# A change to a kernel

A Trainium2 kernel in raw Bass for eight cores. Each change is traced through the code before it is run; then its result is given, and at the end why.

## The inputs

From the reference program:

~~~python
D_MODEL = 1024
BATCH = 8
SEQ = 4096
DEPTH = 1
CHUNK = 64
Q_BLOCK = 128
MIX_WIDTH = D_MODEL
GLA_WIDTH = MIX_WIDTH // 2
DSA_WIDTH = MIX_WIDTH - GLA_WIDTH
GLA_HEADS = 4
GLA_DV = GLA_WIDTH // GLA_HEADS
GLA_DK = GLA_DV // 2
GLA_QK = GLA_HEADS * GLA_DK
GLA_LOWRANK = 16
GLA_TAU = 16.0
DSA_HEADS = 8
DSA_DH = DSA_WIDTH // DSA_HEADS
IDX_HEADS = 8
IDX_DIM = 64
TOPK_MAX = 256
D_FF = 2816
LN_EPS = 1e-5
RMS_EPS = 1e-6
DEEPNORM_ALPHA = (2.0 * DEPTH) ** 0.25
DEEPNORM_BETA = (8.0 * DEPTH) ** -0.25
IN_SPLITS = (GLA_QK, GLA_QK, GLA_WIDTH, GLA_WIDTH, GLA_LOWRANK,
             DSA_WIDTH, DSA_WIDTH, DSA_WIDTH, IDX_HEADS * IDX_DIM, IDX_DIM, IDX_HEADS)
IN_TOTAL = 2 * GLA_QK + 2 * GLA_WIDTH + GLA_LOWRANK + 3 * DSA_WIDTH + IDX_HEADS * IDX_DIM + IDX_DIM + IDX_HEADS
def setup_inputs(seed: int = 0) -> dict:
    key = jax.random.key(seed)
    ks = jax.random.split(key, 17)
    nrm = lambda k, shape, fan_in, gain=1.0: jax.random.normal(k, shape, jnp.float32) * (gain * fan_in ** -0.5)
    return {
        "x": jax.random.normal(ks[0], (BATCH, SEQ, D_MODEL), jnp.float32),
        "w_in": nrm(ks[1], (DEPTH, D_MODEL, IN_TOTAL), D_MODEL),
        "w_gla_a2": nrm(ks[2], (DEPTH, GLA_LOWRANK, GLA_QK), GLA_LOWRANK),
        "b_gla_a": 0.1 * jax.random.normal(ks[3], (DEPTH, GLA_QK), jnp.float32),
        "gla_norm_g": 1.0 + 0.02 * jax.random.normal(ks[4], (DEPTH, GLA_DV), jnp.float32),
        "w_out": nrm(ks[5], (DEPTH, MIX_WIDTH, D_MODEL), MIX_WIDTH, DEEPNORM_BETA),
        "ffn1_w_gu": nrm(ks[6], (DEPTH, D_MODEL, 2 * D_FF), D_MODEL),
        "ffn1_w_down": nrm(ks[7], (DEPTH, D_FF, D_MODEL), D_FF, DEEPNORM_BETA),
        "ffn2_w_gu": nrm(ks[8], (DEPTH, D_MODEL, 2 * D_FF), D_MODEL),
        "ffn2_w_down": nrm(ks[9], (DEPTH, D_FF, D_MODEL), D_FF, DEEPNORM_BETA),
        "ln1_g": 1.0 + 0.02 * jax.random.normal(ks[10], (DEPTH, D_MODEL), jnp.float32),
        "ln1_b": 0.02 * jax.random.normal(ks[11], (DEPTH, D_MODEL), jnp.float32),
        "ln2_g": 1.0 + 0.02 * jax.random.normal(ks[12], (DEPTH, D_MODEL), jnp.float32),
        "ln2_b": 0.02 * jax.random.normal(ks[13], (DEPTH, D_MODEL), jnp.float32),
        "ln3_g": 1.0 + 0.02 * jax.random.normal(ks[14], (DEPTH, D_MODEL), jnp.float32),
        "ln3_b": 0.02 * jax.random.normal(ks[15], (DEPTH, D_MODEL), jnp.float32),
    }
~~~

## The kernel

This version passes the check below. Parts that the changes do not touch are left out, as marked.

~~~python
from contextlib import ExitStack
import numpy as np
import concourse.bass as bass
import concourse.mybir as mybir
from concourse.alu_op_type import AluOpType as ALU
from concourse.bass_utils import run_bass_kernel_spmd
F32 = mybir.dt.float32
BF16 = mybir.dt.bfloat16
AF = mybir.ActivationFunctionType
AX = mybir.AxisListType
D = 1024
DFF = 2816
NFC = 22
SEQ = 4096
NCORES = 8
STK = 512
ALPHA = 2.0 ** 0.25
C_FFN = 0.25 / ALPHA
C_MIX = 1.0 / ALPHA
EPS_LN = 1e-5 / (ALPHA * ALPHA)
RMS_EPS = 1e-6
C_IDX = (64.0 ** -0.5) * (8.0 ** -0.5)
NEG = -30000.0
KIT = 12
TOPK = 256
RING = 3
NCV = 8
O_G1, O_D1, O_PJ, O_WO, O_G2, O_D2 = 0, 22, 34, 50, 54, 76
NCH = 88
MM_FFN = 22 * 16 + 2 * 88
MM_XT = 8
CF_ID = 0
CF_TRIN = 128
CF_CM = 256
CF_WA2 = 384
CF_BA = 640
CF_GN = 896
CF_P2 = 1024
CF_SEL = 1056
CF_GRP = 1184
CF_LNC = 1188
NCF = 1188 + 32
FILLS = [("ik", 7, 1, 0), ("iq0", 1, 1, 0), ("iq1", 2, 0, 1), ("iq2", 0, 1, 0), ("iq3", 7, 0, 1), ("iw", 1, 0, 1),
# ... lines 44 to 50 left out
FIX = {f[0]: n for n, f in enumerate(FILLS)}
CA = [sum(f[2] for f in FILLS[:n + 1]) for n in range(len(FILLS))]
CV = [sum(f[3] for f in FILLS[:n + 1]) for n in range(len(FILLS))]
TA, TV = CA[-1], CV[-1]
CHUNK_OF = {"ga": 0, "ik": 0, "iq": 1, "iw": 3, "dq": 4, "dk": 6, "gq": 8, "gk": 9, "gv": 10, "gg": 12, "dv": 14}
CHUNK_END = ["ik", "iq1", "iq3", "iw", "dq1", "dq3", "dk1", "dk3", "gq1", "gk1", None, "gv3", None, "gg3", None, "dv3"]
def build(T):
    NST = T // STK
    NQB = T // 128
    nc = bass.Bass("TRN2", target_bir_lowering=False, dynamic_dma_scratch_size=4096)
    x_d = nc.dram_tensor("x", [T, D], F32, kind="ExternalInput").ap()
    ws_d = nc.dram_tensor("ws", [NCH, 128, 2048], F32, kind="ExternalInput").ap()
    cf_d = nc.dram_tensor("cf", [128, NCF], F32, kind="ExternalInput").ap()
    lnp_d = nc.dram_tensor("lnp", [6, 128, D], F32, kind="ExternalInput").ap()
    out_d = nc.dram_tensor("out", [T, D], F32, kind="ExternalOutput").ap()
    wb_d = nc.dram_tensor("wb", [NCH, 128, 2048], BF16, kind="Internal").ap()
    hs_d = nc.dram_tensor("hs", [2, 4, 128, D], F32, kind="Internal").ap()
    es = ExitStack()
    def sb(name, shape, dt):
        return es.enter_context(nc.sbuf_tensor("sb_" + name, shape, dt))
    def sem(name):
        return es.enter_context(nc.semaphore(name))
# ... lines 73 to 77 left out
    xTs = [sb("xT0", [128, 8, STK], BF16), sb("xT1", [128, 8, STK], BF16)]
    aT = sb("aT", [128, NFC, STK], BF16)
    acc = sb("acc", [128, 4096], F32)
    qi = sb("qi", [128, 16, 4, 32], BF16)
    qT = sb("qT", [128, 4, STK], BF16)
    rhb = sb("rhb", [128, 8, 512], BF16)
    gub = sb("gub", [128, 2048], F32)
    gb = sb("gb", [128, 2, D], F32)
    omx = sb("omx", [128, 512], BF16)
    cf = sb("cf", [128, NCF], F32)
    identb = sb("identb", [128, 128], BF16)
    qgbd = sb("qgbd", [128, 2, 4, 256], BF16)
    kvm = sb("kvm", [128, 4096], BF16)
    atp = sb("atp", [128, 2048], BF16)
    gsil = sb("gsil", [128, 4, 512], BF16)
    Sst = sb("Sst", [128, 2, 128], F32)
    Sbt = sb("Sbt", [128, 4, 2, 128], BF16)
    wabs = sb("wabs", [128, 4, 2, 4], F32)
    wsgn = sb("wsgn", [128, 4, 2, 4], F32)
    Ssg = sb("Ssg", [128, 32, 32], BF16)
    small = sb("small", [128, 224], F32)
    kgT = kvm[:, 0:1024].rearrange("p (a t) -> p a t", a=2)
    ktok = kvm[:, 1024:2048].rearrange("p (t f) -> p t f", t=4)
    vg = kvm[:, 2048:4096].rearrange("p (t f) -> p t f", t=4)
    mb = kvm
    ATt = atp[:, :].rearrange("p (t f) -> p t f", t=4)
    PT = atp[:, :].rearrange("p (u f) -> p u f", u=2)
    junk = rhb[:, :, :].rearrange("p a t -> p (a t)")
    seg8 = junk[:, 0:512].bitcast(F32).rearrange("p (g e) -> p g e", g=32)
    th = [gub[:, 0:512], gub[:, 512:1024]]
    uc = [gub[:, 1024:1536], gub[:, 1536:2048]]
    xs = gub[:, :].bitcast(BF16).rearrange("p (t d) -> p t d", t=4)
    gaT = acc[:, 0:512]
    E1 = acc[:, 0:1024].rearrange("p (a t) -> p a t", a=2)
    E2 = acc[:, 1024:2048].rearrange("p (a t) -> p a t", a=2)
    spt = acc[:, 2048:3072].rearrange("p (a f) -> p a f", a=4)
    wgrp = acc[:, 3072:3200].rearrange("p (t h g) -> p t h g", t=4, h=8)
    identf = cf[:, CF_ID:CF_ID + 128]
    trin = cf[:, CF_TRIN:CF_TRIN + 128]
    cmask = cf[:, CF_CM:CF_CM + 128]
    wa2p = cf[:, CF_WA2:CF_WA2 + 256]
    ba_b = cf[:, CF_BA:CF_BA + 256]
    gn = cf[:, CF_GN:CF_GN + 128]
    pow2 = cf[:, CF_P2:CF_P2 + KIT + 1]
    one = cf[:, CF_P2:CF_P2 + 1]
    selm = cf[:, CF_SEL:CF_SEL + 128]
    grpm = cf[:, CF_GRP:CF_GRP + 4]
    lncol = cf[:, CF_LNC:CF_LNC + 32].rearrange("p (k j c) -> p k j c", k=2, j=2)
    def sm(a, b):
        return small[:, a:b]
    lnst, lnmv = sm(0, 48), sm(48, 56).rearrange("p (t j) -> p t j", t=4)
    lnvr, lnrs, lnnm = sm(56, 60), sm(60, 64), sm(64, 68)
    mhalf = sm(68, 84)
    gss, grs = sm(84, 100), sm(100, 116)
    rden = sm(116, 124)
    dlast = sm(124, 140).rearrange("p (b a t) -> p b a t", b=2, a=2)
    tauc = sm(140, 141)
    psum = es.enter_context(nc.psum_tensor("ps", [128, 4096], F32))
    ps = [psum[:, i * 512:(i + 1) * 512] for i in range(8)]
    d_cf = sem("d_cf")
    d_cv = [sem("d_cv%d" % i) for i in range(NCV)]
    d_w = [sem("d_w%d" % i) for i in range(RING)]
    d_xs = sem("d_xs")
    d_ld = [sem("d_ld%d" % i) for i in range(4)]
    d_st = [sem("d_st%d" % i) for i in range(4)]
    d_gb = sem("d_gb")
    p_tr, p_g, p_u, p_dc, p_dn = sem("p_tr"), sem("p_g"), sem("p_u"), sem("p_dc"), sem("p_dn")
    p_pj, p_ph, p_ga, p_gate, p_dec = sem("p_pj"), sem("p_ph"), sem("p_ga"), sem("p_gate"), sem("p_dec")
    p_gA, p_gI, p_go, p_gt = sem("p_gA"), sem("p_gI"), sem("p_go"), sem("p_gt")
    p_sc, p_hs, p_mk, p_lg, p_pv, p_om, p_wo = (sem("p_sc"), sem("p_hs"), sem("p_mk"), sem("p_lg"), sem("p_pv"),
                                                 sem("p_om"), sem("p_wo"))
    a_self = sem("a_self")
    a_xT, a_th, a_uc, a_nrm = sem("a_xT"), sem("a_th"), sem("a_uc"), sem("a_nrm")
    a_pj, a_gg, a_gaT, a_dln, a_dE = sem("a_pj"), sem("a_gg"), sem("a_gaT"), sem("a_dln"), sem("a_dE")
    a_Sb, a_sq, a_gT = sem("a_Sb"), sem("a_sq"), sem("a_gT")
    a_rel, a_acc, a_exp, a_omT = sem("a_rel"), sem("a_acc"), sem("a_exp"), sem("a_omT")
    v_self = sem("v_self")
    v_id, v_xT, v_t, v_res, v_var, v_nmr = sem("v_id"), sem("v_xT"), sem("v_t"), sem("v_res"), sem("v_var"), sem("v_nmr")
    v_pj, v_dadd = sem("v_pj"), sem("v_dadd")
    v_AT, v_Ss, v_gss, v_og = sem("v_AT"), sem("v_Ss"), sem("v_gss"), sem("v_og")
    v_sg, v_rel, v_mask, v_om, v_wo = sem("v_sg"), sem("v_rel"), sem("v_mask"), sem("v_om"), sem("v_wo")
    l_init, l_ln, l_g, l_gs, l_aT, l_rs, l_gp = (sem("l_init"), sem("l_ln"), sem("l_g"), sem("l_gs"), sem("l_aT"),
                                                 sem("l_rs"), sem("l_gp"))
    block = es.enter_context(nc.Block())
    SLOTS = range(-1, NST + 1)
    def has_dsa(s):
        return 0 <= s < NST
    def ffns(s):
        return ([(s - 1, 1)] if s >= 1 else []) + ([(s + 1, 0)] if s + 1 < NST else [])
    FNO, LNO, TRO, LDO, STO, W = {}, {}, {}, {}, {}, []
    for s_ in SLOTS:
        if has_dsa(s_):
            W += [("p", s_, o, O_PJ + o) for o in range(16)]
        if s_ >= 1:
            W += [("w", s_ - 1, o, O_WO + o) for o in range(4)]
            LNO[s_ - 1, 1] = len(LNO)
            TRO["y", s_ - 1] = len(TRO)
            LDO["h", s_ - 1] = len(LDO)
        for s2, k_ in ffns(s_):
            if k_ == 0:
                TRO["x", s2] = len(TRO)
                LDO["x", s2] = len(LDO)
            W += [("f", len(FNO), o, (O_G2 if k_ else O_G1) + o) for o in range(34)]
            FNO[s2, k_] = len(FNO)
            LNO[s2, 2 * k_] = len(LNO)
            if k_ == 0:
# ... lines 184 to 187 left out
    FIRST = {}
    for w_ in W:
        FIRST.setdefault(w_[3], len(FIRST))
    CAST = sorted(FIRST, key=lambda c: FIRST[c])
    WPOS = {w_[:3]: j_ for j_, w_ in enumerate(W)}
    def rows(d, s):
        return d[s * STK:(s + 1) * STK, :].rearrange("(a p) d -> a p d", p=128)
    def n_rel(qb):
        return sum(4 * (q // 4 + 1) for q in range(qb))
    def n_kt(qb):
        return sum(q // 4 + 1 for q in range(qb))
    def n_kb(qb):
        return sum(q + 1 for q in range(qb))
# ... lines 201 to 205 left out
        def slack(t):
            n = (4 * s + t + 2) * 128
            v = 2.8 * (s + 1) + 14 * (n * 1.04e-3 + 0.8) + (12 if t < 0 else 2)
            p = 1.75 * (s + 1) + (0.9 * (4 * s + t + 1) if t >= 0 else 6)
            return max(0, (v - p) / 0.25)
# ... lines 211 to 247 left out
    def events(s):
        ev, at = [], 0
        for n, (s2, k) in enumerate(ffns(s)):
# ... lines 251 to 257 left out
            for dh in range(2):
                ev += [(at + 352 + 88 * (dh + 1), "ev", (s2, k), 4 * dh + t4) for t4 in range(4)]
            at += MM_FFN
            ev += [(at, "st", (s2, k), 0), (at + 24, "rs", (s2, k), 0), (at + 28, "nm", (s2, k), 0),
                   (at + 32, "nr", (s2, k), 0), (at + 40, "gb", (s2, k), 0)]
        return sorted(ev, key=lambda e: e[0])
    def due(s):
        us, ev = units(s), events(s)
        out, at, j = [], 0, 0
        for i, u in enumerate(us):
            at += u[3]
            here = []
            while j < len(ev) and (ev[j][0] <= at or i == len(us) - 1):
                here.append(ev[j][1:])
                j += 1
            out.append(here)
        return out
    def fill_wait(e, s, n):
        if FILLS[n][2]:
            e.wait_ge(a_pj, s * TA + CA[n])
        if FILLS[n][3]:
            e.wait_ge(v_pj, s * TV + CV[n])
    def fill_before(n):
        for m in range(n - 1, -1, -1):
            if FILLS[m][1] == FILLS[n][1]:
                return m
        return None
    def chunk_read(e, j):
        kind, n, o, _c = W[j]
        if kind == "f" and o < O_D1:
            e.wait_ge(p_u, n * NFC + o + 1)
        elif kind == "f":
            d = o - O_D1
# ... lines 291 to 302 left out
    def _(pe):
        half = (slice(0, 64), slice(64, 128))
        def weights(kind, n, o):
            j = WPOS[kind, n, o]
            pe.wait_ge(d_w[j % RING], 16 * (j // RING + 1))
            return ring[:, j % RING, :]
        def turned(kind, s):
            tr = TRO[kind, s]
            if kind == "x":
                pe.wait_ge(d_xs, 16 * (s + 1))
            else:
                pe.wait_ge(a_nrm, 4 * (LNO[s, 0 if kind == "h" else 1] + 1))
            for c in range(8):
                if c >= 4:
                    pe.wait_ge(v_xT if c % 2 else a_xT, 4 * tr + (c - 4) // 2 + 1)
                for t4 in range(4):
                    o = ps[c % 4][:, t4 * 128:(t4 + 1) * 128]
                    if kind == "x":
                        ins = pe.matmul(o, xs[:, t4, c * 128:(c + 1) * 128], identb[:], start=t4 == 0, stop=t4 == 3)
                    else:
                        ins = pe.transpose(o, res[:, t4, c * 128:(c + 1) * 128], identf)
                ins.then_inc(p_tr, 1)
                yield
        def ffn(s, k):
            n = FNO[s, k]
            xT = xTs[s % 2]
            tr = TRO["y" if k else "x", s]
            pe.wait_ge(a_xT, 4 * tr + 4)
            pe.wait_ge(v_xT, 4 * tr + 4)
            for fc in range(NFC):
                f = n * NFC + fc
                wv = weights("f", n, fc).rearrange("p (c f) -> p c f", c=8)
                bg, bu = (0, 2)[fc % 2], (1, 3)[fc % 2]
                if fc >= 2:
                    pe.wait_ge(v_t, f - 1)
                for c in range(8):
                    ins = pe.matmul(ps[bg], wv[:, c, 0:128], xT[:, c, :], start=c == 0, stop=c == 7)
                    if c == 7:
                        ins.then_inc(p_g, 1)
                    yield
                if fc >= 2:
                    pe.wait_ge(a_uc, f - 1)
                for c in range(8):
                    ins = pe.matmul(ps[bu], wv[:, c, 128:256], xT[:, c, :], start=c == 0, stop=c == 7)
                    if c == 7:
                        ins.then_inc(p_u, 1)
                    yield
            pe.wait_ge(v_t, (n + 1) * NFC)
            pe.wait_ge(a_uc, (n + 1) * NFC)
            for dh in range(2):
                for g in range(6):
                    wv = weights("f", n, O_D1 + 6 * dh + g).rearrange("p (i f) -> p i f", i=4)
                    for i in range(min(4, NFC - 4 * g)):
                        fc = 4 * g + i
                        if dh == 0:
                            pe.wait_ge(l_aT, n * NFC + fc + 1)
                        for t4 in range(4):
                            if dh == 1 and fc == 0:
                                pe.wait_ge(v_res, 8 * n + t4 + 1)
                            ins = pe.matmul(ps[t4], aT[:, fc, t4 * 128:(t4 + 1) * 128], wv[:, i, :],
                                            start=fc == 0, stop=fc == NFC - 1)
                            if fc == NFC - 1:
                                ins.then_inc(p_dn, 1)
                            elif i == 3 and t4 == 3:
                                ins.then_inc(p_dc, 1)
                            yield
        def stream(s):
            for s2, k in ffns(s):
                if k == 0:
                    if s2 >= 2:
                        pe.wait_ge(v_res, 8 * FNO[s2 - 2, 1] + 8)
                    yield from turned("x", s2)
                yield from ffn(s2, k)
        def projection(s):
            xT = xTs[s % 2]
            tr = TRO["h", s]
            pe.wait_ge(a_xT, 4 * tr + 4)
            pe.wait_ge(v_xT, 4 * tr + 4)
            if s:
                pe.wait_ge(v_om, 4 * s)
                pe.wait_ge(a_omT, 4 * s)
            wv = weights("p", s, 0).rearrange("p (c f) -> p c f", c=8)
            for c in range(8):
                ins = pe.matmul(ps[0], wv[:, c, 0:128], xT[:, c, :], start=c == 0, stop=c == 7)
            ins.then_inc(p_ga, 1)
            for n in range(len(FILLS)):
# ... lines 389 to 407 left out
                elif kind == "iw":
                    wv = weights("p", s, CHUNK_OF[kind]).rearrange("p (c f) -> p c f", c=8)
                    for t4 in range(4):
                        for c in range(8):
                            ins = pe.matmul(ps[bank][:, t4 * 8:t4 * 8 + 8], xT[:, c, t4 * 128:(t4 + 1) * 128],
                                            wv[:, c, 0:8], start=t4 == 0 and c == 0, stop=t4 == 3 and c == 7)
                elif kind in ("gv", "gg", "dv"):
                    if name[2] != "0":
                        continue
                    for i in range(2):
                        wv = weights("p", s, CHUNK_OF[kind] + i).rearrange("p (c f) -> p c f", c=8)
                        for t4 in range(4):
# ... lines 420 to 423 left out
                            for c in range(8):
                                ins = pe.matmul(ps[b4][:, i * 256:(i + 1) * 256], xT[:, c, t4 * 128:(t4 + 1) * 128],
                                                wv[:, c, :], start=i == 0 and c == 0, stop=i == 1 and c == 7)
                            if i == 1:
# ... lines 428 to 431 left out
                else:
                    p = int(name[2]) if len(name) > 2 else 1
                    wv = weights("p", s, CHUNK_OF[kind] + p // 2).rearrange("p (c f) -> p c f", c=8)
                    for c in range(8):
                        ins = pe.matmul(ps[bank], wv[:, c, p % 2 * 128:(p % 2 + 1) * 128], xT[:, c, :],
                                        start=c == 0, stop=c == 7)
                ins.then_inc(p_pj, 1)
# ... lines 439 to 454 left out
        def gla(s, kind, i):
            if kind == "gA":
                pe.wait_ge(a_acc, n_kt(4 * s + 1))
            for t4 in range(4) if kind != "gO" else (i,):
# ... lines 459 to 471 left out
                elif kind == "gO":
# ... lines 473 to 475 left out
                    else:
                        pe.wait_ge(l_init, 1)
                    for h in range(4):
                        hsl = slice(h * 128, (h + 1) * 128)
# ... lines 480 to 489 left out
        def select(s, t4, b):
            qb = 4 * s + t4
            N = (qb + 1) * 128
            nb = 2 * (s + 1)
            c0, k0 = n_rel(qb), n_kt(qb)
            def cols(b):
                return min(512, N - b // 2 * 512)
# ... lines 497 to 524 left out
        def add_mask(u, r, bank):
            return pe.matmul(ps[bank].rearrange("p (h q) -> p h q", h=4)[:, :, half[r]],
                             mb[half[r], u * 128:(u + 1) * 128],
                             identb[half[r], half[r]].unsqueeze(1).to_broadcast([64, 4, 64]),
                             start=False, stop=r != bank % 2)
        def pv(s, t4, u):
            qb = 4 * s + t4
            pe.wait_ge(a_exp, n_kb(qb) + u + 1)
            for h in range(8):
                c = h % 2 * 512 + h // 2 * 128
                ins = pe.matmul(ps[6 + h // 4][:, h % 4 * 65:(h % 4 + 1) * 65], PT[:, u % 2, c:c + 128],
                                Vc[:, u, h * 65:(h + 1) * 65], start=u == 0 and h % 4 == 0,
                                stop=u == qb and h % 4 == 3)
            ins.then_inc(p_pv, 1)
# ... lines 539 to 560 left out
        def om(s, t4):
            qb = 4 * s + t4
            pe.wait_ge(v_om, qb + 1)
            for i in range(4):
                ins = pe.matmul(ps[4][:, i * 128:(i + 1) * 128], omx[:, i * 128:(i + 1) * 128], identb[:],
                                start=i == 0, stop=i == 3)
            ins.then_inc(p_om, 1)
        def wout(s):
            xT = xTs[s % 2]
            pe.wait_ge(a_gT, 4 * s + 4)
            pe.wait_ge(a_omT, 4 * s + 4)
            pe.wait_ge(v_om, 4 * s + 4)
            if s == NST - 1 and s >= 1:
                pe.wait_ge(v_res, 8 * FNO[s - 1, 1] + 8)
            for j in range(4):
                wv = weights("w", s, j).rearrange("p (c f) -> p c f", c=8)
                for t4 in range(4):
# ... lines 578 to 580 left out
                    for c in range(8):
                        ins = pe.matmul(ps[n % 8][:, 0:256], xT[:, c, t4 * 128:(t4 + 1) * 128], wv[:, c, :],
                                        start=c == 0, stop=c == 7)
                    ins.then_inc(p_wo, 1)
            pe.wait_ge(v_wo, 16 * s + 16)
        pe.wait_ge(d_cf, 16)
        pe.wait_ge(v_id, 1)
        for s in SLOTS:
            if has_dsa(s):
# ... lines 590 to 614 left out
    def _(act):
        def turned(kind, s, c):
            tr = TRO[kind, s]
            act.wait_ge(p_tr, 8 * tr + c + 1)
            dst = xTs[s % 2][:, c, :]
            if kind == "x":
                act.activation(dst, ps[c % 4], AF.Copy).then_inc(a_xT, 1)
            else:
                k = 0 if kind == "h" else 1
                act.activation(dst, ps[c % 4], AF.Identity, scale=lncol[:, k, 0, c:c + 1],
                               bias=lncol[:, k, 1, c:c + 1]).then_inc(a_xT, 1)
        def normalise(s, k):
            ln = LNO[s, k]
            act.wait_ge(v_nmr, ln + 1)
            for t4 in range(4):
                r = res[:, t4, :]
                act.activation(r, r, AF.Identity, scale=lnrs[:, t4:t4 + 1],
                               bias=lnnm[:, t4:t4 + 1]).then_inc(a_nrm, 1)
        def event(s, kind, which, i):
            if kind == "th":
                f = FNO[which] * NFC + i
                act.wait_ge(p_g, f + 1)
                if i >= 2:
                    act.wait_ge(l_aT, f - 1)
                act.activation(th[i % 2], ps[(0, 2)[i % 2]], AF.Tanh, scale=0.5).then_inc(a_th, 1)
            elif kind == "uc":
                f = FNO[which] * NFC + i
                act.wait_ge(p_u, f + 1)
                if i >= 2:
                    act.wait_ge(l_aT, f - 1)
                act.activation(uc[i % 2], ps[(1, 3)[i % 2]], AF.Copy).then_inc(a_uc, 1)
            elif kind == "xT" and i % 2 == 0:
                turned("x", which[0], i)
            elif kind == "nr":
                normalise(which[0], 2 * which[1])
        def projection(s):
            tok0 = s * STK
            if s:
                act.wait_ge(v_mask, 4 * s)
            act.wait_ge(p_ga, s + 1)
            act.activation(gaT, ps[0], AF.Copy).then_inc(a_gaT, 1)
            for n in range(len(FILLS)):
                name, bank, na, _nv = FILLS[n]
                kind = name.rstrip("0123456789")
                pv = ps[bank]
                if kind == "gg":
                    t4 = int(name[2])
                    act.wait_ge(p_pj, s * len(FILLS) + n + 1)
                    if t4 >= 2:
                        act.wait_ge(l_gs, 4 * s + t4 - 1)
                    act.activation(th[t4 % 2], pv, AF.Tanh, scale=0.5).then_inc(a_gg, 1)
                if not na:
                    continue
# ... lines 668 to 680 left out
                else:
                    dst = Vc[:, s * 4 + int(name[2]), :].rearrange("p (h e) -> p h e", e=65)[:, :, 0:64]
                    pv = pv.rearrange("p (h e) -> p h e", e=64)
                act.activation(dst, pv, AF.Copy).then_inc(a_pj, 1)
                if name == "iq0":
                    act.wait_ge(v_dadd, s + 1)
# ... lines 687 to 696 left out
        def state(s, t4):
            gi = 4 * s + t4
            act.wait_ge(v_Ss, gi + 1)
            nxt = (t4 + 1) % 4
            if gi + 1 >= 4:
                act.wait_ge(p_go, gi + 1 - 3)
            act.activation(Sbt[:, nxt, 0, :], Sst[:, 0, :], AF.Identity, scale=dlast[:, s % 2, 0, t4:t4 + 1])
            act.activation(Sbt[:, nxt, 1, :], Sst[:, 1, :], AF.Identity,
                           scale=dlast[:, s % 2, 1, t4:t4 + 1]).then_inc(a_Sb, 1)
        def gla(s, kind, i):
# ... lines 707 to 718 left out
            elif kind == "gT":
                for t4 in range(4):
                    act.wait_ge(p_gt, 4 * s + t4 + 1)
                    act.activation(xTs[s % 2][:, 0:4, t4 * 128:(t4 + 1) * 128],
                                   ps[4 + t4].rearrange("p (a t) -> p a t", a=4), AF.Copy).then_inc(a_gT, 1)
        def select(s, t4, b):
            qb = 4 * s + t4
            N = (qb + 1) * 128
# ... lines 727 to 738 left out
            if b >= 1 and b % 2 == 0:
                kt = b // 2 - 1
                ncol = min(512, N - kt * 512)
                act.wait_ge(p_hs, c0 // 2 + b)
                act.activation(acc[:, kt * 512:kt * 512 + ncol], ps[7][:, 0:ncol], AF.Copy).then_inc(a_acc, 1)
        def attend(s, t4, u):
            u0 = n_kb(4 * s + t4)
            act.wait_ge(p_lg, u0 + u + 1)
            if u0 + u >= 2:
                act.wait_ge(p_pv, u0 + u - 1)
            act.activation(PT[:, u % 2, :], psum[:, 4 * 512:6 * 512], AF.Exp, scale=0.125).then_inc(a_exp, 1)
        def om(s, t4):
            act.wait_ge(p_om, 4 * s + t4 + 1)
            act.activation(xTs[s % 2][:, 4:8, t4 * 128:(t4 + 1) * 128], ps[4].rearrange("p (a t) -> p a t", a=4),
                           AF.Copy).then_inc(a_omT, 1)
        act.wait_ge(l_init, 1)
        act.wait_ge(d_cf, 16)
        for s in SLOTS:
# ... lines 757 to 762 left out
            for (kind, t, i, _n), evs in zip(units(s), due(s)):
# ... lines 764 to 769 left out
                elif kind[0] == "g":
                    gla(s, kind, i)
                for ev in evs:
                    event(s, *ev)
            if s + 1 < NST:
                for c in range(0, 8, 2):
                    turned("h", s + 1, c)
    @block.vector
    def _(dve):
        own = [0]
        def after_own():
            dve.wait_ge(v_self, own[0])
        def mine(ins):
            ins.then_inc(v_self, 1)
            own[0] += 1
        def turned(kind, s, c):
            tr = TRO[kind, s]
            dve.wait_ge(p_tr, 8 * tr + c + 1)
            dst = xTs[s % 2][:, c, :]
            if kind == "x":
                dve.tensor_copy(dst, ps[c % 4]).then_inc(v_xT, 1)
            else:
                k = 0 if kind == "h" else 1
                dve.tensor_scalar(dst, ps[c % 4], lncol[:, k, 0, c:c + 1], lncol[:, k, 1, c:c + 1], ALU.mult,
                                  ALU.add).then_inc(v_xT, 1)
        def statistics(s, k):
            ln = LNO[s, k]
            if ln:
                dve.wait_ge(a_nrm, 4 * ln)
            for t4 in range(4):
                mine(dve.bn_stats(lnst[:, 12 * t4:12 * t4 + 6], res[:, t4, 0:512]))
                mine(dve.bn_stats(lnst[:, 12 * t4 + 6:12 * t4 + 12], res[:, t4, 512:1024]))
            after_own()
            for t4 in range(4):
                mine(dve.bn_aggr(lnmv[:, t4, :], lnst[:, 12 * t4:12 * t4 + 12]))
            after_own()
            dve.tensor_scalar(lnvr, lnmv[:, :, 1], EPS_LN, None, ALU.add).then_inc(v_var, 1)
        def mean_term(s, k):
            ln = LNO[s, k]
            dve.wait_ge(l_rs, ln + 1)
            dve.scalar_tensor_tensor(lnnm, lnmv[:, :, 0], -1.0, lnrs, ALU.mult, ALU.mult).then_inc(v_nmr, 1)
        def event(s, kind, which, i):
            n = FNO[which]
            if kind == "th":
                f = n * NFC + i
                dve.wait_ge(a_th, f + 1)
                dve.scalar_tensor_tensor(th[i % 2], th[i % 2], 1.0, ps[(0, 2)[i % 2]], ALU.add,
                                         ALU.mult).then_inc(v_t, 1)
            elif kind == "ev":
                dh, t4 = i // 4, i % 4
                dve.wait_ge(p_dn, 8 * n + i + 1)
                if dh == 0:
                    if which[1] == 0:
                        dve.wait_ge(d_ld[t4], 16 * (LDO["x", which[0]] + 1))
                    else:
                        dve.wait_ge(l_ln, 4 * LNO[which[0], 1] + t4 + 1)
                r = res[:, t4, dh * 512:(dh + 1) * 512]
                dve.scalar_tensor_tensor(r, ps[t4], C_FFN, r, ALU.mult, ALU.add).then_inc(v_res, 1)
            elif kind == "st":
                dve.wait_ge(v_res, 8 * n + 8)
                statistics(which[0], 2 * which[1])
            elif kind == "nm":
                mean_term(which[0], 2 * which[1])
            elif kind == "xT" and i % 2 == 1:
                turned("x", which[0], i)
        def projection(s):
            dve.wait_ge(p_gate, s + 1)
            dve.tensor_tensor(spt, psum[:, 3 * 512:5 * 512].rearrange("p (a f) -> p a f", a=4),
                              ba_b.unsqueeze(1).to_broadcast([128, 4, 256]), ALU.add).then_inc(v_dadd, 1)
            for n in range(len(FILLS)):
# ... lines 840 to 845 left out
                if kind == "gq":
                    p = int(name[2])
                    dve.wait_ge(a_dE, s + 1)
                    for hh in range(2):
                        r = slice(hh * 64, (hh + 1) * 64)
                        ins = dve.scalar_tensor_tensor(qgbd[r, p, :, hh * 128:(hh + 1) * 128],
                                                       pv[r, :].rearrange("p (a t) -> p a t", a=4), 0.125,
                                                       E1[r, p, :].rearrange("p (a t) -> p a t", a=4),
                                                       ALU.mult, ALU.mult)
                elif kind == "gk":
                    p = int(name[2])
                    ins = dve.tensor_tensor(kgT[:, p, :], pv, E2[:, p, :], ALU.mult)
                elif kind == "kt":
                    ins = dve.tensor_copy(ktok[:, 2:4, :], pv.rearrange("p (t f) -> p t f", t=2))
                elif kind == "iq":
                    ins = dve.tensor_copy(qi[:, :, int(name[2]), :], pv.rearrange("p (g q) -> p g q", g=16))
                elif kind == "gg":
                    t4 = int(name[2])
                    dve.wait_ge(a_gg, 4 * s + t4 + 1)
                    ins = dve.scalar_tensor_tensor(th[t4 % 2], th[t4 % 2], 1.0, pv, ALU.add, ALU.mult)
                elif kind == "iw":
                    ins = dve.tensor_tensor(
                        wgrp, pv[:, 0:32].rearrange("p (t h) -> p t h", t=4).unsqueeze(3).to_broadcast([128, 4, 8, 4]),
                        grpm.unsqueeze(1).unsqueeze(1).to_broadcast([128, 4, 8, 4]), ALU.mult)
                else:
                    wt = pv[:, 0:128].rearrange("p (t h g) -> p t h g", t=4, h=8)
                    for p in range(4):
                        r = slice(32 * p, 32 * p + 32)
                        mine(dve.tensor_scalar(wsgn[r], wt[r, :, 2 * p:2 * p + 2, :], 0.0, 2.0, ALU.is_ge, ALU.mult))
                    after_own()
                    mine(dve.tensor_scalar(wsgn[:], wsgn[:], -1.0, None, ALU.add))
                    after_own()
                    for p in range(4):
                        r = slice(32 * p, 32 * p + 32)
                        ins = dve.scalar_tensor_tensor(wabs[r], wt[r, :, 2 * p:2 * p + 2, :], C_IDX, wsgn[r],
                                                       ALU.mult, ALU.mult)
                ins.then_inc(v_pj, 1)
                if kind == "wt":
                    dve.tensor_tensor(Ssg[:], wsgn[:].rearrange("p t r g -> p (t r g)").unsqueeze(2).to_broadcast(
                        [128, 32, 32]), selm[:, 0:32].unsqueeze(1).to_broadcast([128, 32, 32]),
                        ALU.mult).then_inc(v_sg, 1)
        def gla(s, kind, i):
            if kind == "gA":
                for t4 in range(4):
                    dve.wait_ge(p_gA, 4 * s + t4 + 1)
                    dve.tensor_tensor(ATt[:, t4, :].rearrange("p (h t) -> p h t", h=4),
                                      ps[4 + t4].rearrange("p (h t) -> p h t", h=4),
                                      cmask.unsqueeze(1).to_broadcast([128, 4, 128]), ALU.mult).then_inc(v_AT, 1)
            elif kind == "gI":
                for t4 in range(4):
# ... lines 896 to 911 left out
            elif kind == "gO" and i == 3:
                dve.wait_ge(a_sq, 4 * s + 4)
                dve.tensor_scalar(gss, gss, 4.0 / 128.0, 4.0 * RMS_EPS, ALU.mult, ALU.add).then_inc(v_gss, 1)
            elif kind == "gT":
                dve.wait_ge(l_gp, s + 1)
                dve.wait_ge(l_gs, 4 * s + 4)
                for t4 in range(4):
                    for h in range(4):
# ... lines 920 to 924 left out
        def relu(s, t4, b):
            qb = 4 * s + t4
            N = (qb + 1) * 128
# ... lines 928 to 931 left out
            for g in (1, 3):
# ... lines 933 to 936 left out
                dve.tensor_scalar(rhb[:, i % 8, 0:ncol], ps[4 + i % 3][:, 0:ncol], wabs[:, t4, r, g:g + 1], 0.0,
                                  ALU.mult, ALU.max).then_inc(v_rel, 1)
        def search(s, t4):
            qb = 4 * s + t4
            N = (qb + 1) * 128
            a = acc[:, 0:N]
            dve.wait_ge(a_acc, n_kt(qb + 1))
            mine(dve.memset(acc[0:64, N - 64:N], -1e30))
            after_own()
            tau = tauc
            if qb >= 2:
                mn, mx = sm(160, 161), sm(161, 162)
                cc, h0, cnt, pm = sm(162, 163), sm(163, 164), sm(164, 165), sm(165, 166)
                hk = sm(168, 168 + KIT + 1)
                tau = sm(166, 167)
                segv = a.rearrange("p (j g) -> p g j", g=32)
                for g in range(32):
                    mine(dve.max(seg8[:, g, :], segv[:, g, :]))
                    if g % 8 == 7:
                        yield N * 0.26e-3 + 0.8
                after_own()
                mine(dve.tensor_reduce(mn, seg8[:, :, 7], AX.X, ALU.min))
                mine(dve.tensor_reduce(mx, seg8[:, :, 7], AX.X, ALU.max))
                after_own()
                mine(dve.tensor_tensor(cc, mx, mn, ALU.add))
                mine(dve.tensor_tensor(h0, mx, mn, ALU.subtract))
                after_own()
                mine(dve.tensor_scalar(cc, cc, 0.5, None, ALU.mult))
                mine(dve.tensor_scalar(h0, h0, 0.5, None, ALU.mult))
                after_own()
                mine(dve.tensor_scalar(hk, pow2, h0, None, ALU.mult))
                after_own()
                yield 1.5
                for k in range(KIT):
                    mine(dve.tensor_scalar(junk[:, 0:N], a, cc, 0.0, ALU.is_ge, ALU.add, accum_out=cnt))
                    after_own()
                    mine(dve.tensor_scalar(pm, cnt, TOPK - 0.5, 0.5, ALU.is_ge, ALU.subtract))
                    after_own()
                    mine(dve.scalar_tensor_tensor(cc, pm, hk[:, k:k + 1], cc, ALU.mult, ALU.add))
                    after_own()
                    yield N * 1.04e-3 + 0.8
                mine(dve.tensor_tensor(tau, cc, hk[:, KIT:KIT + 1], ALU.subtract))
                after_own()
            else:
                dve.wait_ge(l_init, 1)
                yield 0.1
        def mask(s, t4):
            qb = 4 * s + t4
            N = (qb + 1) * 128
            if t4 == 0:
                dve.wait_ge(p_go, 4 * s + 4)
            if qb:
                dve.wait_ge(p_lg, n_kb(qb))
            dve.tensor_scalar(mb[:, 0:N], acc[:, 0:N], sm(166, 167) if qb >= 2 else tauc, NEG, ALU.is_lt,
                              ALU.mult).then_inc(v_mask, 1)
        def output(s, t4):
            qb = 4 * s + t4
            dve.wait_ge(p_pv, n_kb(qb + 1))
            if qb:
                dve.wait_ge(p_om, qb)
            pv = psum[:, 6 * 512:8 * 512].rearrange("p (b f) -> p b f", b=2)[:, :, 0:260].rearrange(
                "p b (h e) -> p b h e", e=65)
            rd = rden.rearrange("p (b h) -> p b h", b=2)
            mine(dve.reciprocal(rd.unsqueeze(3), pv[:, :, :, 64:65]))
            after_own()
            for b in range(2):
                ins = dve.tensor_tensor(omx[:, b * 256:(b + 1) * 256].rearrange("p (h e) -> p h e", e=64),
                                        pv[:, b, :, 0:64], rd[:, b, :].unsqueeze(2).to_broadcast([128, 4, 64]),
                                        ALU.mult)
            ins.then_inc(v_om, 1)
        def wout(s):
            for j in range(4):
                for t4 in range(4):
                    n = 4 * j + t4
                    r = res[:, t4, j * 256:(j + 1) * 256]
                    dve.wait_ge(p_wo, 16 * s + n + 1)
                    if j == 0:
                        dve.wait_ge(d_ld[t4], 16 * (LDO["h", s] + 1))
                    dve.scalar_tensor_tensor(r, ps[n % 8][:, 0:256], C_MIX, r, ALU.mult,
                                             ALU.add).then_inc(v_wo, 1)
        COST = {"th": 0.7, "ev": 0.7, "st": 7.5, "nm": 0.3, "xT": 0.35}
        def stretch(s, t, us, evs):
            steps = search(s, t + 1) if -1 <= t < 3 and has_dsa(s) else iter(())
            masked = not (-1 <= t < 3 and has_dsa(s))
            clock, mine_clock = 0.0, 0.0
            for (kind, tt, i, n), ev in zip(us, evs):
                clock += max(0.9 + 0.25 * n, 1.85) if kind == "att" else 0.25 * n
                if kind in ("tail", "om") and not masked:
                    while mine_clock < clock - 0.25 * n:
                        c = next(steps, None)
                        if c is None:
                            mask(s, t + 1)
                            masked = True
                            break
                        mine_clock += c
                else:
                    while mine_clock < clock:
                        c = next(steps, None)
                        if c is None:
                            mine_clock = clock
                            break
                        mine_clock += c
                if kind == "pv":
                    output(s, t)
                    mine_clock += 1.3
                for e in ev:
                    event(s, *e)
                    mine_clock = max(mine_clock, clock) + COST.get(e[0], 0.0)
            if not masked:
                for _ in steps:
                    pass
                mask(s, t + 1)
        dve.wait_ge(d_cf, 16)
        dve.wait_ge(l_init, 1)
        dve.tensor_copy(identb[:], identf).then_inc(v_id, 1)
        for s in SLOTS:
            if has_dsa(s):
# ... lines 1054 to 1079 left out
    def _(pool):
        issued = [0]
        def cast(upto):
            while issued[0] < min(upto, NCH):
                i = issued[0]
                if i >= NCV:
                    pool.wait_ge(d_cv[i % NCV], 16 * (i // NCV))
                pool.dma_start(out=wb_d[CAST[i]], in_=ws_d[CAST[i]],
                               max_dma_last_dim=4096).then_inc(d_cv[i % NCV], 16)
                issued[0] += 1
        def load_gb(ln):
            k = {v: key[1] for key, v in LNO.items()}.get(ln)
            if k is None:
                return
            if ln:
                pool.wait_ge(l_ln, 4 * ln)
            for j in range(2):
                pool.dma_start(out=gb[:, j, :], in_=lnp_d[2 * k + j]).then_inc(d_gb, 16)
        def gain_bias(s, k):
            ln = LNO[s, k]
            pool.wait_ge(d_gb, 32 * (ln + 1))
            for t4 in range(4):
                r = res[:, t4, :]
                pool.wait_ge(a_nrm, 4 * ln + t4 + 1)
                if k < 2:
                    pool.wait_ge(p_tr, 8 * TRO["y" if k else "h", s] + 8)
                pool.tensor_tensor(r, r, gb[:, 0, :], ALU.mult).then_inc(l_g, 1)
                pool.wait_ge(l_g, 4 * ln + t4 + 1)
                pool.tensor_tensor(r, r, gb[:, 1, :], ALU.add).then_inc(l_ln, 1)
                if k != 1:
                    pool.wait_ge(l_ln, 4 * ln + t4 + 1)
                    dst = rows(out_d, s)[t4] if k else hs_d[s % 2, t4]
                    pool.dma_start(out=dst, in_=r).then_inc(d_st[t4], 16)
            load_gb(ln + 1)
        def rsqrt(s, k):
            pool.wait_ge(v_var, LNO[s, k] + 1)
            pool.tensor_tensor(lnrs, lnvr, mhalf[:, 0:4], ALU.pow).then_inc(l_rs, 1)
        def stage_x(s):
            pool.dma_start(out=xs, in_=x_d[s * STK:(s + 1) * STK, :].rearrange("(a p) d -> p a d",
                                                                               p=128)).then_inc(d_xs, 16)
        def event(s, kind, which, i):
            if kind == "uc":
                f = FNO[which] * NFC + i
                pool.wait_ge(v_t, f + 1)
                pool.wait_ge(a_uc, f + 1)
                pool.tensor_tensor(aT[:, i, :], th[i % 2], uc[i % 2], ALU.mult).then_inc(l_aT, 1)
                if s < 0:
                    cast(NCV + 1 + i if i < NFC - 1 else 38)
                elif s == 0:
                    cast(54 + 2 * (i + 1))
            elif kind == "xs":
                pool.wait_ge(l_aT, (FNO[which[0] - 2, 1] + 1) * NFC)
                stage_x(which[0])
            elif kind == "rs":
                rsqrt(which[0], 2 * which[1])
            elif kind == "gb" and which[1] == 1:
                gain_bias(which[0], 2)
        stage_x(0)
        cast(NCV)
        pool.memset(Vc[:], 1.0)
        pool.memset(Sst[:], 0.0)
        pool.memset(Sbt[:], 0.0)
        pool.memset(dlast, 1.0)
        pool.memset(mhalf, -0.5)
        pool.memset(tauc, -1e29)
        pool.memset(qgbd[:], 0.0).then_inc(l_init, 1)
        load_gb(0)
        for s in SLOTS:
            if has_dsa(s):
                for t4 in range(4):
                    pool.wait_ge(v_pj, s * TV + CV[FIX["gg%d" % t4]])
                    pool.tensor_tensor(gsil[:, t4, :].rearrange("p (h v) -> p h v", h=4),
                                       th[t4 % 2].rearrange("p (h v) -> p h v", h=4),
                                       gn.unsqueeze(1).to_broadcast([128, 4, 128]), ALU.mult).then_inc(l_gs, 1)
                if s == 0 and NST > 1:
                    pool.wait_ge(l_gs, 4)
                    stage_x(1)
            if s >= 1:
                rsqrt(s - 1, 1)
                gain_bias(s - 1, 1)
            for (kind, t, i, _n), evs in zip(units(s), due(s)):
                if kind == "gO" and i == 3:
                    pool.wait_ge(v_gss, s + 1)
                    pool.tensor_tensor(grs, gss, mhalf, ALU.pow).then_inc(l_gp, 1)
                for ev in evs:
                    event(s, *ev)
            if s + 1 < NST:
                gain_bias(s + 1, 0)
# ... lines 1168 to 1172 left out
    def _(sp):
        def load_rows(kind, s, stored):
            for t4 in range(4):
                if stored is not None:
                    sp.wait_ge(d_st[t4], 16 * (STO[stored] + 1))
                src = rows(x_d, s)[t4] if kind == "x" else hs_d[s % 2, t4]
                sp.dma_start(out=res[:, t4, :], in_=src).then_inc(d_ld[t4], 16)
        sp.dma_start(out=cf[:], in_=cf_d).then_inc(d_cf, 16)
        load_rows("x", 0, None)
        for j, (kind, n, o, c) in enumerate(W):
# ... lines 1183 to 1187 left out
            for s in range(1, NST):
                if (kind, n, o) == ("f", FNO[s, 0], 12):
                    load_rows("x", s, ("h", 0) if s == 1 else ("o", s - 2))
            if kind == "p" and n >= 1 and o == 8:
# ... lines 1192 to 1196 left out
def _chunk_cols(w, cols_list):
    out = np.zeros((128, 8, 256), np.float32)
    o = 0
    for cols in cols_list:
        sel = w[:, cols]
        n = sel.shape[1]
        out[:, :, o:o + n] = sel.reshape(8, 128, n).transpose(1, 0, 2)
        o += n
    return out.reshape(128, 2048)
def _build_ws(w_in, w_out, w_gu1, w_d1, w_gu2, w_d2):
    chunks = []
    def ffn_chunks(w_gu, w_d):
        for fc in range(NFC):
            chunks.append(_chunk_cols(w_gu, [np.arange(fc * 128, (fc + 1) * 128),
                                             np.arange(DFF + fc * 128, DFF + (fc + 1) * 128)]))
        for dh in range(2):
            for g in range(6):
                a = np.zeros((128, 4, 512), np.float32)
                for i in range(4):
                    fc = 4 * g + i
                    if fc < NFC:
                        a[:, i, :] = w_d[fc * 128:(fc + 1) * 128, dh * 512:(dh + 1) * 512]
                chunks.append(a.reshape(128, 2048))
# ... lines 1220 to 1254 left out
_NC_CACHE = {}
# ... lines 1256 to 1273 left out
def kernel(**inputs):
    res = _run(inputs, SEQ)
    out = np.stack([np.asarray(r["out"], np.float32) for r in res.results], 0)
    return out
~~~

## The check

Each version is built for the chip and then run in the instruction-level simulator with its race detector on. The run must end, and the outputs must be finite and agree with the reference within bounds. A version can fail by a data race, a semaphore race, a deadlock, NaN or inf, wrong values, a read of memory that it has not written, or a refusal by the build. The simulator fills memory that was never written with NaN and refuses most reads of bytes that still belong to an earlier tile.

## Change 1, to the kernel above

~~~diff
--- before.py
+++ after.py
@@ -105,7 +105,6 @@
     junk = rhb[:, :, :].rearrange("p a t -> p (a t)")
     seg8 = junk[:, 0:512].bitcast(F32).rearrange("p (g e) -> p g e", g=32)
     th = [gub[:, 0:512], gub[:, 512:1024]]
-    uc = [gub[:, 1024:1536], gub[:, 1536:2048]]
     xs = gub[:, :].bitcast(BF16).rearrange("p (t d) -> p t d", t=4)
     gaT = acc[:, 0:512]
     E1 = acc[:, 0:1024].rearrange("p (a t) -> p a t", a=2)
@@ -147,17 +146,18 @@
     p_sc, p_hs, p_mk, p_lg, p_pv, p_om, p_wo = (sem("p_sc"), sem("p_hs"), sem("p_mk"), sem("p_lg"), sem("p_pv"),
                                                  sem("p_om"), sem("p_wo"))
     a_self = sem("a_self")
-    a_xT, a_th, a_uc, a_nrm = sem("a_xT"), sem("a_th"), sem("a_uc"), sem("a_nrm")
+    a_xT, a_th, a_nrm = sem("a_xT"), sem("a_th"), sem("a_nrm")
     a_pj, a_gg, a_gaT, a_dln, a_dE = sem("a_pj"), sem("a_gg"), sem("a_gaT"), sem("a_dln"), sem("a_dE")
     a_Sb, a_sq, a_gT = sem("a_Sb"), sem("a_sq"), sem("a_gT")
     a_rel, a_acc, a_exp, a_omT = sem("a_rel"), sem("a_acc"), sem("a_exp"), sem("a_omT")
     v_self = sem("v_self")
-    v_id, v_xT, v_t, v_res, v_var, v_nmr = sem("v_id"), sem("v_xT"), sem("v_t"), sem("v_res"), sem("v_var"), sem("v_nmr")
+    v_id, v_xT, v_t, v_aT, v_res, v_var, v_nmr = (sem("v_id"), sem("v_xT"), sem("v_t"), sem("v_aT"), sem("v_res"),
+                                                  sem("v_var"), sem("v_nmr"))
     v_pj, v_dadd = sem("v_pj"), sem("v_dadd")
     v_AT, v_Ss, v_gss, v_og = sem("v_AT"), sem("v_Ss"), sem("v_gss"), sem("v_og")
     v_sg, v_rel, v_mask, v_om, v_wo = sem("v_sg"), sem("v_rel"), sem("v_mask"), sem("v_om"), sem("v_wo")
-    l_init, l_ln, l_g, l_gs, l_aT, l_rs, l_gp = (sem("l_init"), sem("l_ln"), sem("l_g"), sem("l_gs"), sem("l_aT"),
-                                                 sem("l_rs"), sem("l_gp"))
+    l_init, l_ln, l_g, l_gs, l_rs, l_gp = (sem("l_init"), sem("l_ln"), sem("l_g"), sem("l_gs"), sem("l_rs"),
+                                           sem("l_gp"))
     block = es.enter_context(nc.Block())
     SLOTS = range(-1, NST + 1)
     def has_dsa(s):
@@ -341,21 +341,20 @@
                         ins.then_inc(p_g, 1)
                     yield
                 if fc >= 2:
-                    pe.wait_ge(a_uc, f - 1)
+                    pe.wait_ge(v_aT, f - 1)
                 for c in range(8):
                     ins = pe.matmul(ps[bu], wv[:, c, 128:256], xT[:, c, :], start=c == 0, stop=c == 7)
                     if c == 7:
                         ins.then_inc(p_u, 1)
                     yield
-            pe.wait_ge(v_t, (n + 1) * NFC)
-            pe.wait_ge(a_uc, (n + 1) * NFC)
+            pe.wait_ge(v_aT, (n + 1) * NFC)
             for dh in range(2):
                 for g in range(6):
                     wv = weights("f", n, O_D1 + 6 * dh + g).rearrange("p (i f) -> p i f", i=4)
                     for i in range(min(4, NFC - 4 * g)):
                         fc = 4 * g + i
                         if dh == 0:
-                            pe.wait_ge(l_aT, n * NFC + fc + 1)
+                            pe.wait_ge(v_aT, n * NFC + fc + 1)
                         for t4 in range(4):
                             if dh == 1 and fc == 0:
                                 pe.wait_ge(v_res, 8 * n + t4 + 1)
@@ -635,14 +634,8 @@
                 f = FNO[which] * NFC + i
                 act.wait_ge(p_g, f + 1)
                 if i >= 2:
-                    act.wait_ge(l_aT, f - 1)
+                    act.wait_ge(v_aT, f - 1)
                 act.activation(th[i % 2], ps[(0, 2)[i % 2]], AF.Tanh, scale=0.5).then_inc(a_th, 1)
-            elif kind == "uc":
-                f = FNO[which] * NFC + i
-                act.wait_ge(p_u, f + 1)
-                if i >= 2:
-                    act.wait_ge(l_aT, f - 1)
-                act.activation(uc[i % 2], ps[(1, 3)[i % 2]], AF.Copy).then_inc(a_uc, 1)
             elif kind == "xT" and i % 2 == 0:
                 turned("x", which[0], i)
             elif kind == "nr":
@@ -815,6 +808,11 @@
                 dve.wait_ge(a_th, f + 1)
                 dve.scalar_tensor_tensor(th[i % 2], th[i % 2], 1.0, ps[(0, 2)[i % 2]], ALU.add,
                                          ALU.mult).then_inc(v_t, 1)
+            elif kind == "uc":
+                f = n * NFC + i
+                dve.wait_ge(v_t, f + 1)
+                dve.wait_ge(p_u, f + 1)
+                dve.tensor_tensor(aT[:, i, :], th[i % 2], ps[(1, 3)[i % 2]], ALU.mult).then_inc(v_aT, 1)
             elif kind == "ev":
                 dh, t4 = i // 4, i % 4
                 dve.wait_ge(p_dn, 8 * n + i + 1)
@@ -1014,7 +1012,7 @@
                         dve.wait_ge(d_ld[t4], 16 * (LDO["h", s] + 1))
                     dve.scalar_tensor_tensor(r, ps[n % 8][:, 0:256], C_MIX, r, ALU.mult,
                                              ALU.add).then_inc(v_wo, 1)
-        COST = {"th": 0.7, "ev": 0.7, "st": 7.5, "nm": 0.3, "xT": 0.35}
+        COST = {"th": 0.7, "uc": 0.7, "ev": 0.7, "st": 7.5, "nm": 0.3, "xT": 0.35}
         def stretch(s, t, us, evs):
             steps = search(s, t + 1) if -1 <= t < 3 and has_dsa(s) else iter(())
             masked = not (-1 <= t < 3 and has_dsa(s))
@@ -1120,15 +1118,14 @@
         def event(s, kind, which, i):
             if kind == "uc":
                 f = FNO[which] * NFC + i
-                pool.wait_ge(v_t, f + 1)
-                pool.wait_ge(a_uc, f + 1)
-                pool.tensor_tensor(aT[:, i, :], th[i % 2], uc[i % 2], ALU.mult).then_inc(l_aT, 1)
+                if s <= 0:
+                    pool.wait_ge(v_aT, f + 1)
                 if s < 0:
                     cast(NCV + 1 + i if i < NFC - 1 else 38)
                 elif s == 0:
                     cast(54 + 2 * (i + 1))
             elif kind == "xs":
-                pool.wait_ge(l_aT, (FNO[which[0] - 2, 1] + 1) * NFC)
+                pool.wait_ge(v_aT, (FNO[which[0] - 2, 1] + 1) * NFC)
                 stage_x(which[0])
             elif kind == "rs":
                 rsqrt(which[0], 2 * which[1])
~~~

### Trace

1. Hunks in order.
 - The `uc` views of `gub[:, 1024:2048]` go. `xs` still covers all of `gub`.
 - Semaphores `a_uc` and `l_aT` go, `v_aT` comes.
 - PE: the up-bank wait becomes `v_aT >= f - 1`. Before the down matmuls, one `v_aT >= (n + 1) * NFC` replaces the `v_t` and `a_uc` waits. The per-chunk wait becomes `v_aT`.
 - ACT: the `th` wait moves to `v_aT`; the `uc` event goes.
 - DVE: a new `uc` event multiplies `th[i % 2]` by PSUM bank 1 or 3 into `aT[:, i, :]`.
 - `COST` gains `"uc"`.
 - Pool: the multiply goes; a `v_aT` wait remains for s <= 0; `xs` waits on `v_aT`.

2. Is the new operand set legal? `dve.tensor_tensor(aT[:, i, :], th[i % 2], ps[(1, 3)[i % 2]], ALU.mult)` has one SBUF fp32 input, one PSUM fp32 input and a bf16 SBUF output, each [128, 512]. The Trainium skill's PSUM page allows VectorE at most one tensor input from PSUM, and there is exactly one here. The narrow-write rule concerns PSUM outputs, and this output is in SBUF. The value is (1 + tanh)·g·u as before, since the removed copy was fp32 to fp32. Legal, and numerically unchanged.

3. Same-engine dependency: the `th` event writes `th[i % 2]` in place on DVE, and the next DVE instruction may be `uc`, which reads it. The Trainium skill's vector page says that queue order does not make such a read safe without a semaphore. `dve.wait_ge(v_t, f + 1)` stands before the multiply. For n = 0, i = 0 it waits for 1, which that `th` event increments on completion; for i = 21 it waits for 22. The read is ordered.

4. PSUM banks 1 and 3. PE writes bank 1 at fc = 0; DVE reads it after `p_u >= 1`. PE writes bank 1 again at fc = 2 after `v_aT >= f - 1` = 1, so item 0 has been read. Middle, fc = 10 in n = 1: f = 32, the wait is 31, so items up to index 30 (fc = 8) are done. Last, fc = 21: f = 21 in n = 0, the wait is 20, covering fc = 19 on bank 3. Banks 0 and 2 keep the `v_t >= f - 1` wait. Down matmuls write banks 0 to 3 after `v_aT >= 22`. Each `v_aT` follows its `v_t`, so the dropped `v_t` wait is implied. ACT's tanh reads precede `v_t` through `a_th`. No two engines meet in a bank.

5. `th` reuse within an FFN. ACT for i = 2 waits `v_aT >= f - 1` = 1, so the DVE read of `th[0]` for i = 0 is finished. For i < 2 there is no such wait: can ACT of the next FFN overwrite `th[0]` before item 20 is multiplied? ACT waits `p_g`, and the PE got there only after `pe.wait_ge(v_aT, (n + 1) * NFC)` of the preceding FFN. ACT's `gg` writes in a projection follow PE's `p_pj` in the same way.

6. `aT` reuse. DVE writes `aT[:, 0, :]` of FFN n + 1 after `p_u`, which PE increments after all down matmuls of FFN n; the TensorE page states that matmuls complete in program order. Down reads wait `v_aT >= n * NFC + fc + 1`. Both directions are ordered.

7. `xs` overlays `th`. In slot s >= 1 Pool waits `v_aT >= (FNO[which[0] - 2, 1] + 1) * NFC`, so every DVE read of `th` in FFN (s - 1, 1) has landed. But Pool itself read `th` for `gsil` in that slot's projection; formerly `l_aT`, a later Pool instruction, stood between. Is that read still ordered with the DMA? In Pool's order `gsil` precedes `rsqrt(s - 1, 1)`, which raises `l_rs`. DVE's `mean_term` waits `l_rs`, ACT's `normalise` waits `v_nmr`, PE's `turned("y")` waits `a_nrm`, then `p_g`, ACT `th`, DVE `v_aT`. Completion of the later Pool instruction covers the earlier one on each core, so the chain reaches the DMA. Slot 0 keeps `pool.wait_ge(l_gs, 4)`. PE's earlier reads of the old `xs` precede the `p_u` behind `v_aT`. The upper half of `gub` now serves `xs` alone.

8. Could the move to DVE lock up? ACT's `th` for i + 2 needs item i. Before, the same `th` wait on `l_aT` needed ACT's own `uc` i, so in the shared sorted event list `uc` i must stand before `th` i + 2; DVE follows that list. DVE's `th` i + 1 needs only items up to i - 1 through ACT, so either order of `th` i + 1 and `uc` i works. Then `uc` i needs `p_u`, and PE's up matmul for i needs item i - 2, already earlier in the list.

9. At the end of gate and up, PE now blocks on DVE's `uc` 21 where it blocked on ACT's. DVE's possible blocks nearby are `mask` (`p_lg`), `output` (`p_pv`) and `search` (`a_acc`). If the event lay in a unit after the one where PE blocks, ACT's `attend` there, waiting `p_lg`, would have been a similar hazard. PE's `v_res` wait at dh = 1 already depends on DVE `ev` events placed at exactly `at + 352 + 88`. The `th`/`uc` positions and PE's unit loop are left out, so this closes by inference rather than by a printed position.

10. Remaining uses. No printed line names `a_uc`, `l_aT` or `uc[...]` after the change. DVE's printed `stretch` passes every event to `event`; the loop in lines 1054 to 1079 is left out, so handling outside `stretch` is not visible. Pool's casts in slots -1 and 0 are still paced, by `v_aT >= f + 1`, which implies the former `v_t`. In later slots Pool runs ahead only as far as its `v_var`, `a_nrm`, `v_gss` and `v_pj` waits. Its `grs` write follows `v_gss`, and `lnvr` and `lnrs` reuse stays behind `a_nrm`.

11. Weighing. No fault was met. The riskiest new access is the DVE read of banks 1 and 3 with `th`; `dve.wait_ge(v_t, f + 1)`, `dve.wait_ge(p_u, f + 1)` and PE's `v_aT >= f - 1` close it. The residual doubt is a cycle between DVE's added waits and the unseen unit order. The forecast is a pass.

Verdict before the run: it passes the check (chance of passing: 88 in 100).

### Result

The version passed the check. It also gave the right result on a Trainium2 chip.

## Why change 1 passed

A near version failed with a data race:

~~~text
PsumBankConflict: PSUM bank conflict (core 0): PE WRITE(ps) and the earlier DVE READ(ps) both use PSUM bank 3, partitions 0-31, and nothing orders them: the earlier instruction is DVE instruction #49 and engine PE is only synchronized with DVE instructions through #48.
Prior Instruction I-39088 : DVE TensorTensor out=[dt.bfloat16@sb_aT_set+10752:[[11264, 128], [1, 512]]] in=[dt.float32@sb_gub_set+512:[[2048, 128], [1, 512]], dt.float32@ps_set+1536:[[4096, 128], [1, 512]]] op=AluOpType.mult  update:S[v_aT]++1
[cut]
~~~

From that version to this one:

~~~diff
--- before.py
+++ after.py
@@ -348,5 +348,5 @@
                         ins.then_inc(p_u, 1)
                     yield
-            pe.wait_ge(v_t, (n + 1) * NFC)
+            pe.wait_ge(v_aT, (n + 1) * NFC)
             for dh in range(2):
                 for g in range(6):
~~~

The change moves the last reader of banks 1 and 3 to DVE: `dve.tensor_tensor(aT[:, i, :], th[i % 2], ps[(1, 3)[i % 2]], ALU.mult).then_inc(v_aT, 1)`. PE's down matmuls then write `ps[t4]`, banks 0 to 3, beginning at fc = 0. The per-chunk wait there needs only `v_aT` at n * 22 + 1, so it does not protect the last two items. `pe.wait_ge(v_aT, (n + 1) * NFC)` does: its value is met only when `uc` 21 has finished reading bank 3.

The near version waited on `v_t` at that place. `v_t` counts the `th` multiplies, which touch banks 0 and 2. Its message names the missed read: `sb_aT_set+10752` is 21 × 512, item 21; `ps_set+1536` is bank 3. That read is DVE #49 and PE is synchronized only through #48, likely the `th` multiply of item 21. Before the change, `pe.wait_ge(a_uc, (n + 1) * NFC)` covered ACT's read of the bank.

The deciding rule is the PSUM page's: engines sharing a bank and quadrant must be ordered by semaphore; the message applies the same rule. Within an FFN, `pe.wait_ge(v_aT, f - 1)` guards the up banks. The DVE read of its own `th` result is held by `dve.wait_ge(v_t, f + 1)`.

The trace in hindsight. Step 4 decided it: "Down matmuls write banks 0 to 3 after `v_aT >= 22`" (n = 0) is the wait the near version lacked.

Step 11 is false where "PE's `v_aT >= f - 1` close it": at fc = 21 of n = 0 that value is 20, covering items 0 to 19. Items 20 and 21 need `(n + 1) * NFC`, which step 4 had.

Step 10 is incomplete in "only as far as its v_var, a_nrm, v_gss and v_pj waits": `gain_bias` also waits on `d_gb` and `p_tr`, and the `xs` event on `v_aT`.

Step 9's list of DVE's possible blocks is incomplete too: `mask` also waits on `p_go` and `output` on `p_om`. Step 9 inferred the unit order, whose lines are left out, and steps 5 and 10 lean on left-out projection and DVE loop lines. The simulator and chip runs ended, which settles the deadlock doubt for this kernel.

To carry over. When a PSUM read moves to another engine and no drain of that engine or draining barrier stands between, check that the next writer of that bank waits, directly or through a chain of waits, on the new reader's own semaphore up to its last item or on that of a later compute instruction of the same engine; a semaphore of the same engine's preceding instruction does not cover it.
